# A change to a kernel

A Trainium2 kernel in Tile. Each change is traced through the code before it is run; then its result is given, and at the end why.

## The inputs

From the reference program:

~~~python
D_MODEL = 2048
BATCH = 1
SEQ = 1024
DEPTH = 1
N_MIXERS = 3
EXPAND = 2
D_INNER = EXPAND * D_MODEL
CHUNK = 128
A_GROUPS = 8
A_GROUP_DIM = D_INNER // A_GROUPS
B_GROUPS = 8
B_GROUP_DIM = D_INNER // B_GROUPS
POOL_WINDOWS = (2, 4, 8, 16)
C_GROUPS = len(POOL_WINDOWS)
C_GROUP_DIM = D_INNER // C_GROUPS
EPS = 1e-6
kernel_name = "hybrid_gmlp_fnet_pool_encoder"
_drawn_inputs = setup_inputs
def setup_inputs(seed: int = 0) -> dict:
    key = jax.random.key(seed)
    ks = jax.random.split(key, 20)
    na, nb, nc = _layers_of_kind(0), _layers_of_kind(1), _layers_of_kind(2)
    f32 = jnp.float32
    nrm = lambda k, shape, s: jax.random.normal(k, shape, f32) * s
    din = D_MODEL ** -0.5
    dout = D_INNER ** -0.5
    return {
        "x": jax.random.normal(ks[0], (BATCH, SEQ, D_MODEL), f32),
        "a_norm": 1.0 + nrm(ks[1], (na, D_MODEL), 0.05),
        "a_w_in": nrm(ks[2], (na, D_MODEL, 3 * D_INNER), din),
        "a_v_gain": 1.0 + nrm(ks[3], (na, D_INNER), 0.05),
        "a_w_s": nrm(ks[4], (na, A_GROUPS, CHUNK, CHUNK), 0.5 * CHUNK ** -0.5),
        "a_b_s": 1.0 + nrm(ks[5], (na, A_GROUPS, CHUNK), 0.1),
        "a_w_out": nrm(ks[6], (na, D_INNER, D_MODEL), dout),
        "b_norm": 1.0 + nrm(ks[7], (nb, D_MODEL), 0.05),
        "b_w_in": nrm(ks[8], (nb, D_MODEL, 2 * D_INNER), din),
        "b_w_mix": nrm(ks[9], (nb, B_GROUPS, B_GROUP_DIM, B_GROUP_DIM), B_GROUP_DIM ** -0.5),
        "b_w_out": nrm(ks[10], (nb, D_INNER, D_MODEL), dout),
        "c_norm": 1.0 + nrm(ks[11], (nc, D_MODEL), 0.05),
        "c_w_in": nrm(ks[12], (nc, D_MODEL, 2 * D_INNER), din),
        "c_w_mix": nrm(ks[13], (nc, C_GROUPS, C_GROUP_DIM, C_GROUP_DIM), C_GROUP_DIM ** -0.5),
        "c_scale": 1.0 + nrm(ks[14], (nc, D_INNER), 0.1),
        "c_w_out": nrm(ks[15], (nc, D_INNER, D_MODEL), dout),
        "final_norm": 1.0 + nrm(ks[16], (D_MODEL,), 0.05),
    }
def setup_inputs(seed=0):
    import zlib
    import numpy as np
    out = dict(_drawn_inputs(seed))
    spreads = {}
    factors = {'a_v_gain': 6.355}
    for name, (base, spread) in spreads.items():
        noise = np.random.default_rng([zlib.crc32(name.encode()), seed]).standard_normal(out[name].shape)
        drawn = base * np.exp(spread * noise) if base else spread * noise
        out[name] = __import__('jax').numpy.asarray(drawn.astype(out[name].dtype))
    for name, factor in factors.items():
        out[name] = (out[name] * factor).astype(out[name].dtype)
    return out
~~~

## The kernel

This version passes the check below. Lines that stand in the diff are not repeated here, as marked.

~~~python
from contextlib import ExitStack
import concourse.bass as bass
import concourse.tile as tile
from concourse import mybir
from concourse._compat import with_exitstack
F32 = mybir.dt.float32
F32R = mybir.dt.float32r
AF = mybir.ActivationFunctionType
ALU = mybir.AluOpType
PSUM = bass.MemoryType.PSUM
# ... lines 11 to 326 stand in the diff
    import concourse.tile as _tile
    from concourse import mybir as _mybir
    from concourse.bass_utils import run_bass_kernel_spmd as _run
    x = _np.asarray(inputs["x"])[0]
    d = x.shape[1]
    laid = {
        "x": x,
        "xT": x.T,
        "g_in": _np.asarray(inputs["a_norm"])[0].reshape(d // P, P).T,
        "w_in": _np.asarray(inputs["a_w_in"])[0],
        "gain": _np.asarray(inputs["a_v_gain"]),
        "wsT": _np.asarray(inputs["a_w_s"])[0].transpose(0, 2, 1),
        "bsT": _np.asarray(inputs["a_b_s"])[0].T,
        "w_out": _np.asarray(inputs["a_w_out"])[0],
        "fnorm": _np.asarray(inputs["final_norm"]).reshape(1, d),
    }
    nc = _bacc.Bacc("TRN2", target_bir_lowering=False, num_devices=1)
    arrays, args = {}, []
    for name, a in laid.items():
        a = _np.ascontiguousarray(a)
        arrays[f"in_{name}"] = a
        args.append(nc.dram_tensor(f"in_{name}", a.shape, _mybir.dt.from_np(a.dtype), kind="ExternalInput").ap())
    args.append(nc.dram_tensor("out", x.shape, _mybir.dt.float32, kind="ExternalOutput").ap())
    with _tile.TileContext(nc) as tc:
        gmlp_kernel(tc, *args)
    r = _run(nc, [arrays], core_ids=[0])
    return r.results[0]["out"].reshape(inputs["x"].shape)
~~~

## The check

Each version is built for the chip and then run in the instruction-level simulator with its race detector on. The run must end, and the outputs must be finite and agree with the reference within bounds. A version can fail by a data race, a semaphore race, a deadlock, NaN or inf, wrong values, a read of memory that it has not written, or a refusal by the build. The simulator fills memory that was never written with NaN and refuses most reads of bytes that still belong to an earlier tile. Tile gives a tile its slot at its first write; tiles of one tag take their slots in the order in which the code first writes them, while other ready work may be reordered; a deadlock over slots is found when the kernel is built.

## Change 1, to the kernel above

~~~diff
--- before.py
+++ after.py
@@ -11,316 +11,392 @@
 DRAM = bass.MemoryType.DRAM
 P = 128
 EPS = 1e-6
+A_OF = {1: (11, 1, 22), 2: (21, 1, 22), 3: (11,), 4: (22,), 5: (11, 1, 12), 6: (21, -1, 11), 7: (12, -1, 22)}
+B_OF = {1: (11, 1, 22), 2: (11,), 3: (12, -1, 22), 4: (21, -1, 11), 5: (22,), 6: (11, 1, 12), 7: (21, 1, 22)}
+IN_ORDER = (1, 2, 5, 4, 3, 7, 6)
+OUT_ORDER = (3, 5, 2, 4, 1, 7, 6)
+TO_C = {1: ((11, 1), (22, 1)), 2: ((21, 1), (22, -1)), 3: ((12, 1), (22, 1)), 4: ((11, 1), (21, 1)),
+        5: ((12, 1), (11, -1)), 6: ((22, 1),), 7: ((11, 1),)}
+DONE_AFTER = {3: (), 5: (12,), 2: (), 4: (21,), 1: (), 7: (11,), 6: (22,)}
 @with_exitstack
 def gmlp_kernel(ctx, tc, x, xT, g_in, w_in, gain, wsT, bsT, w_out, fnorm, out):
     nc = tc.nc
     S, D = x.shape
     E = w_out.shape[0]
-    KT = D // P
-    ET = E // P
     NCH = S // P
+    HCH = NCH // 2
+    HT = S // 2
     G = wsT.shape[0]
     C = E // G
     CB = C // P
-    KU = 2
-    HCH = NCH // 2
-    AHEAD = 3
-    HT = HCH * P
+    JI = D // P // 4
+    JO = E // P // 4
+    NV = G // 2
+    AHEAD, LOADS = 2, 3
     main = ctx.enter_context(tc.tile_pool(name="main", bufs=1))
-    wp = ctx.enter_context(tc.tile_pool(name="wp", bufs=2))
     ps = ctx.enter_context(tc.tile_pool(name="ps", bufs=1, space=PSUM))
     dram = ctx.enter_context(tc.tile_pool(name="dram", bufs=1, space=DRAM))
-    def bank(n, name):
-        return ps.tile([P, 512], F32, tag=f"bank{n}", name=name)
-    g_sb = main.tile([P, KT], F32, tag="g_sb", name="g_sb")
+    SLOTS = {"big": 25, "hl": 6, "sum": 3, "ax": 16}
+    def slot(tag, name, dt=F32):
+        return main.tile([P, 2, C], dt, tag=tag, name=name, bufs=SLOTS[tag])
+    def bank_set(n, name):
+        return [ps.tile([P, 2, 512], F32, tag=f"set{n}_{t}", name=f"{name}_{t}") for t in range(2)]
+    def const(shape, name):
+        return main.tile(shape, F32, tag=name, name=name)
+    g_sb = const([P, D // P], "g_sb")
     nc.gpsimd.dma_start(out=g_sb, in_=g_in)
-    bs_sb = main.tile([P, G], F32, tag="bs_sb", name="bs_sb")
+    bs_sb = const([P, G], "bs_sb")
     nc.gpsimd.dma_start(out=bs_sb, in_=bsT)
-    mhalf = main.tile([P, NCH], F32, tag="mhalf", name="mhalf")
+    mhalf = const([P, NCH], "mhalf")
     nc.gpsimd.memset(mhalf, -0.5)
-    warm = main.tile([P, 1], F32, tag="warm", name="warm")
-    nc.vector.memset(warm, 0.0)
-    nc.scalar.activation(out=warm, in_=warm, func=AF.Copy)
-    rx = main.tile([P, NCH], F32, tag="rx", name="rx")
-    rv = main.tile([P, NCH], F32, tag="rv", name="rv")
-    ssx = main.tile([P, NCH], F32, tag="ssx", name="ssx")
-    ssv = main.tile([P, NCH, G], F32, tag="ssv", name="ssv")
-    ssv_t = main.tile([P, NCH], F32, tag="ssv_t", name="ssv_t")
+    ws_sb = const([P, G, P], "ws_sb")
+    nc.gpsimd.dma_start(out=ws_sb, in_=wsT.rearrange("g q p -> q g p"))
+    rv = const([P, NCH], "rv")
+    ssv = const([P, NCH, G], "ssv")
+    ssv_t = const([P, NCH], "ssv_t")
     def inv_rms(ss, width, r):
         m = main.tile([P, ss.shape[1]], F32, tag="m_inv", name="m_inv", bufs=2)
         nc.vector.tensor_scalar(out=m, in0=ss, scalar1=1.0 / width, scalar2=EPS, op0=ALU.mult, op1=ALU.add)
         nc.gpsimd.tensor_tensor(out=r, in0=m, in1=mhalf[:, : ss.shape[1]], op=ALU.pow)
-    def split(hi, lo, raw):
-        nc.vector.tensor_copy(out=hi, in_=raw)
+    def split(raw, hi, lo):
+        nc.scalar.activation(out=hi, in_=raw, func=AF.Copy)
         nc.vector.tensor_tensor(out=lo, in0=raw, in1=hi.bitcast(F32), op=ALU.subtract)
-    def mm3(acc, ah, al, bh, bl, start, stop):
-        nc.tensor.matmul(out=acc, lhsT=ah, rhs=bh, start=start, stop=False)
-        nc.tensor.matmul(out=acc, lhsT=ah, rhs=bl, start=False, stop=False)
-        nc.tensor.matmul(out=acc, lhsT=al, rhs=bh, start=False, stop=stop)
-    stream = []
-    raws, parts = {}, {}
-    def load_weights(t):
-        if t in raws or t * KU >= len(stream):
-            return
-        w, k, col = stream[t * KU]
-        raws[t] = wp.tile([P, KU, C], F32, tag="w_raw", name="w_raw", bufs=3)
-        src = w[k * P:(k + KU) * P, col:col + C].rearrange("(u p) c -> p u c", p=P)
-        if t == 0:
-            for u in range(KU):
-                nc.sync.dma_start(out=raws[t][:, u], in_=src[:, u])
-        else:
-            nc.sync.dma_start(out=raws[t], in_=src)
-    def split_weights(s):
-        if s in parts or s >= len(stream):
-            return
-        load_weights(s // KU)
-        raw = raws[s // KU]
-        hi = wp.tile([P, C], F32R, tag="w_hi", name="w_hi", bufs=AHEAD + 1)
-        lo = wp.tile([P, C], F32R, tag="w_lo", name="w_lo", bufs=AHEAD + 1)
-        split(hi, lo, raw[:, s % KU])
-        parts[s] = hi, lo
-    def feed(s, ahead=AHEAD):
-        for i in range(s, s + ahead + 1):
-            split_weights(i)
-            load_weights(i // KU + 1)
-            if i % KU == KU - 1:
-                load_weights(i // KU + 2)
-    order_in = [E + g * C for g in range(G)]
-    for g in range(G):
-        order_in += [g * C, 2 * E + g * C]
-    for col in order_in:
-        stream += [(w_in, k, col) for k in range(KT)]
-    base_out = len(stream)
-    for half in range(2):
-        for j in range(D // C):
-            stream += [(w_out, k, j * C) for k in range(ET)]
+    def mm3(acc, ah, al, bh, bl, start, stop, on=False):
+        nc.tensor.matmul(out=acc, lhsT=ah, rhs=bh, start=start, stop=False, skip_group_check=on)
+        nc.tensor.matmul(out=acc, lhsT=ah, rhs=bl, start=False, stop=False, skip_group_check=on)
+        nc.tensor.matmul(out=acc, lhsT=al, rhs=bh, start=False, stop=stop, skip_group_check=on)
+    def combine(of, load, tag, name):
+        if len(of) == 1:
+            return load(of[0])
+        a, b = load(of[0]), load(of[2])
+        s = slot("sum", name)
+        nc.vector.tensor_tensor(out=s, in0=a, in1=b, op=ALU.add if of[1] > 0 else ALU.subtract)
+        return s
+    strips = [((E + 2 * i * C), (E + (2 * i + 1) * C)) for i in range(NV)]
+    strips += [(g * C, 2 * E + g * C) for g in range(G)]
+    outs = [(0, C), (2 * C, 3 * C)]
+    steps = [("in", s, p, j) for s in range(len(strips)) for p in IN_ORDER for j in range(JI)]
+    n_in = len(steps)
+    steps += [("out", s, p, j) for p in OUT_ORDER for s in range(len(outs)) for j in range(JO)]
     v_dram = [[dram.tile([P, HCH, C], F32, tag=f"v{g}_{h}", name=f"v{g}_{h}") for h in range(2)] for g in range(G)]
     y_dram = [[dram.tile([P, CB, HT], F32, tag=f"y{g}_{h}", name=f"y{g}_{h}") for h in range(2)] for g in range(G)]
-    h_hi, h_lo = [], []
-    y_hi, y_lo = [{}, {}], [{}, {}]
-    def tile_e(name):
-        return main.tile([P, C], F32, tag="e", name=name, bufs=3)
-    def tile_t(name):
-        return main.tile([P, 4, C], F32, tag="t", name=name, bufs=2)
-    def load_y(half, i):
-        g, b = divmod(i * KU, CB)
-        yh = main.tile([P, KU, HT], F32R, tag=f"h_hi{i}", name=f"y_hi{half}_{i}")
-        yl = main.tile([P, KU, HT], F32R, tag=f"h_lo{i}", name=f"y_lo{half}_{i}")
-        for u in range(KU):
-            yr = tile_e("yr")
-            nc.gpsimd.dma_start(out=yr, in_=y_dram[g][half][:, b + u, :])
-            split(yh[:, u], yl[:, u], yr)
-        y_hi[half][i], y_lo[half][i] = yh, yl
-    def load_h(k):
-        hi = main.tile([P, S], F32R, tag=f"h_hi{k}", name=f"h_hi{k}")
-        lo = main.tile([P, S], F32R, tag=f"h_lo{k}", name=f"h_lo{k}")
-        for t in range(0, S, 512):
-            raw = tile_e("h_raw")
-            (nc.scalar if k == 0 else nc.sync).dma_start(out=raw, in_=xT[k * P:(k + 1) * P, t:t + 512])
-            nc.scalar.activation(out=hi[:, t:t + 512], in_=raw, func=AF.Copy, scale=g_sb[:, k:k + 1])
+    a_dram = {(p, j): [dram.tile([P, 2, HT], F32, tag=f"a{p}_{j}{l}", name=f"a{p}_{j}{l}") for l in "hl"]
+              for p in IN_ORDER for j in range(JI)}
+    wraw, yraw, wparts, aparts = {}, {}, {}, {}
+    hx = {}
+    def load_w(step, block):
+        kind, s, p, j = step
+        mat, cols, n = (w_in, strips, JI) if kind == "in" else (w_out, outs, JO)
+        cached = kind == "in" and s > 0
+        key = (kind, s, 0 if cached else p, block, j)
+        if key not in wraw:
+            k = ((block // 10 - 1) * n + j) * 2 * P
+            col = cols[s][block % 10 - 1]
+            wraw[key] = slot("big", "w_raw")
+            nc.sync.dma_start(
+                out=wraw[key], in_=mat[k:k + 2 * P, col:col + C].rearrange("(u p) c -> p u c", p=P))
+        return wraw[key]
+    def load_y(step, block):
+        _, _, p, j = step
+        key = (p, block, j)
+        if key not in yraw:
+            g, b = divmod(((block % 10 - 1) * JO + j) * 2, CB)
+            yraw[key] = slot("big", "y_raw")
+            nc.gpsimd.dma_start(out=yraw[key], in_=y_dram[g][block // 10 - 1][:, b:b + 2, :])
+        return yraw[key]
+    def prefetch(i):
+        if i >= len(steps):
+            return
+        kind, s, p, j = step = steps[i]
+        for block in B_OF[p][::2]:
+            load_w(step, block)
+        if kind == "in" and s > 0:
+            parts = [slot("big", f"a_{l}", F32R) for l in ("hi", "lo")]
+            for t, d in zip(parts, a_dram[p, j]):
+                nc.sync.dma_start(out=t.bitcast(F32), in_=d)
+            aparts[i] = parts
+        if kind == "out" and s == 0:
+            for block in A_OF[p][::2]:
+                load_y(step, block)
+    normal = set()
+    def h_block(step, block):
+        key = ((block % 10 - 1) * JI + step[3], block // 10 - 1)
+        t = hx[key]
+        if key not in normal:
+            normal.add(key)
+            for u in range(2):
+                k = key[0] * 2 + u
+                nc.vector.scalar_tensor_tensor(
+                    out=t[:, u], in0=t[:, u], scalar=g_sb[:, k:k + 1], in1=r_b[:, key[1]],
+                    op0=ALU.mult, op1=ALU.mult)
+        return t
+    def feed(i):
+        if i >= len(steps):
+            return
+        kind, s, p, j = step = steps[i]
+        first = kind == "in" and s == 0
+        if first or (kind == "out" and s == 0):
+            load = h_block if first else load_y
+            raw = combine(A_OF[p], lambda b: load(step, b), "sum", "a_sum")
+            parts = [slot("ax", f"a_{l}", F32R) for l in ("hi", "lo")]
+            split(raw, *parts)
+            aparts[i] = parts
+            if first:
+                for t, d in zip(parts, a_dram[p, j]):
+                    nc.gpsimd.dma_start(out=d, in_=t.bitcast(F32))
+        elif kind == "out":
+            aparts[i] = aparts[i - JO]
+        raw = combine(B_OF[p], lambda b: load_w(step, b), "sum", "w_sum")
+        wparts[i] = [slot("hl", f"w_{l}", F32R) for l in ("hi", "lo")]
+        split(raw, *wparts[i])
+    todo = []
+    def work(n):
+        for _ in range(min(n, len(todo))):
+            todo.pop(0)()
+    ones = slot("sum", "ones")
+    nc.vector.memset(ones[:, 0, :P], 1.0)
+    ss_x = bank_set(0, "ss_x")[0]
+    order_x = [(jj, h) for j in range(JI) for jj in (j, JI + j) for h in range(2)]
+    for n, (jj, h) in enumerate(order_x):
+        t = hx[jj, h] = slot("big", "x_t")
+        nc.sync.dma_start(
+            out=t, in_=xT[jj * 2 * P:(jj + 1) * 2 * P, h * HT:(h + 1) * HT].rearrange("(u p) c -> p u c", p=P))
+        sq = slot("ax", "sq_x")
+        nc.scalar.activation(out=sq, in_=t, func=AF.Square)
+        for u in range(2):
+            nc.tensor.matmul(out=ss_x[:, h], lhsT=ones[:, 0, :P], rhs=sq[:, u], start=n < 2 and u == 0,
+                             stop=n >= len(order_x) - 2 and u == 1)
+    for i in range(LOADS):
+        prefetch(i)
+    m_x, r_b, t_x = slot("ax", "m_x"), slot("sum", "r_b"), slot("ax", "t_x")
+    nc.vector.tensor_scalar(out=m_x, in0=ss_x, scalar1=1.0 / D, scalar2=EPS, op0=ALU.mult, op1=ALU.add)
+    nc.scalar.activation(out=t_x, in_=m_x, func=AF.Sqrt)
+    nc.vector.reciprocal(out=r_b, in_=t_x)
+    nc.vector.tensor_tensor(out=t_x, in0=r_b, in1=r_b, op=ALU.mult)
+    nc.vector.scalar_tensor_tensor(out=t_x, in0=t_x, scalar=-0.5, in1=m_x, op0=ALU.mult, op1=ALU.mult)
+    nc.vector.scalar_tensor_tensor(out=r_b, in0=t_x, scalar=1.5, in1=r_b, op0=ALU.add, op1=ALU.mult)
+    def finish_v(g, half, t, v, gains):
+        sq = slot("ax", "sq_v")
+        for c in range(2):
+            n = half * HCH + 2 * t + c
+            nc.scalar.activation(out=sq[:, c], in_=v[:, c], func=AF.Square, accum_out=ssv[:, n, g:g + 1])
+            nc.vector.tensor_tensor(out=v[:, c], in0=v[:, c], in1=gains[:, g % 2], op=ALU.mult)
+        nc.gpsimd.dma_start(out=v_dram[g][half][:, 2 * t:2 * t + 2], in_=v)
+    def finish_rv():
+        nc.vector.tensor_reduce(out=ssv_t, in_=ssv, axis=mybir.AxisListType.X, op=ALU.add)
+        inv_rms(ssv_t, E, rv)
+    Q = 32
+    spatial = {}
+    def prepare_spatial(g, c):
+        vr = slot("ax", "v_raw")
+        h, t = divmod(c, 2)
+        nc.gpsimd.dma_start(out=vr, in_=v_dram[g][h][:, 2 * t:2 * t + 2])
+        vp = [slot("ax", f"v_{l}", F32R) for l in ("hi", "lo")]
+        split(vr, *vp)
+        if c % 2 == 0:
+            spatial["w"] = slot("ax", "ws_hl", F32R).rearrange("p a (l b) -> p a l b", l=4)
+        ws = spatial["w"]
+        for u in range(2):
+            n = 2 * c + u
+            at = 2 * (c % 2) + u
+            wh, wl = ws[:, 0, at], ws[:, 1, at]
+            nc.scalar.activation(out=wh, in_=ws_sb[:, g], func=AF.Copy, scale=rv[:, n:n + 1])
             nc.vector.scalar_tensor_tensor(
-                out=lo[:, t:t + 512], in0=raw, scalar=g_sb[:, k:k + 1], in1=hi[:, t:t + 512].bitcast(F32),
+                out=wl, in0=ws_sb[:, g], scalar=rv[:, n:n + 1], in1=wh.bitcast(F32),
                 op0=ALU.mult, op1=ALU.subtract)
-        h_hi.append(hi)
-        h_lo.append(lo)
-    def sum_sq_x(n):
-        xc = tile_t("xc")
-        nc.sync.dma_start(out=xc.rearrange("p a b -> p (a b)"), in_=x[n * P:(n + 1) * P, :])
-        nc.scalar.activation(out=xc, in_=xc, func=AF.Square, accum_out=ssx[:, n:n + 1])
-    halves = [range(HCH), range(HCH, NCH)]
-    done = [0]
-    def project(name, hook=None, start=None):
-        s0 = done[0] * KT
-        done[0] += 1
-        first = s0 == 0
-        accs = {}
-        blocks = [((0, 1), halves)] if not first else [((0,), [range(NCH)]), ((1,), [range(NCH)])]
-        blocks += [((k,), [range(NCH)]) for k in range(2, KT - 2)] + [((KT - 2, KT - 1), halves)]
-        for ks, parts_n in blocks:
-            if first:
-                for k in ks:
-                    if k == 0:
-                        load_h(0)
-                feed(s0 + ks[0], min(AHEAD, ks[0] + 1))
-                for k in ks:
-                    if k + 1 < KT and len(h_hi) <= k + 1:
-                        load_h(k + 1)
-            else:
-                feed(s0 + ks[0])
-            for ns in parts_n:
-                if ks[0] == 0:
-                    if start is not None:
-                        start(ns)
-                    for n in ns:
-                        accs[n] = bank(n, f"{name}{n}")
-                for k in ks:
-                    hi, lo = parts[s0 + k]
-                    for n in ns:
-                        t = slice(n * P, (n + 1) * P)
-                        mm3(accs[n], h_hi[k][:, t], h_lo[k][:, t], hi, lo, k == 0, k == KT - 1)
-            if hook is not None:
-                for k in ks:
-                    hook(k)
-        return accs
-    with tc.tile_pool(name="pa", bufs=2) as pa:
-        ws_sb = pa.tile([P, G, P], F32, tag="ws_sb", name="ws_sb", bufs=1)
-        nc.gpsimd.dma_start(out=ws_sb, in_=wsT.rearrange("g q p -> q g p"))
-        def finish_v(g, n, v4):
-            v = v4[:, n % 4]
-            sq = tile_e("sq")
-            nc.scalar.activation(out=sq, in_=v, func=AF.Square, accum_out=ssv[:, n, g:g + 1])
-            nc.vector.tensor_tensor(out=v, in0=v, in1=gains[g], op=ALU.mult)
-            if n % HCH == HCH - 1:
-                nc.gpsimd.dma_start(out=v_dram[g][n // HCH], in_=v4)
-        gains, todo = {}, []
-        def step(k):
-            if todo:
-                todo.pop(0)()
-        def first_step(k):
-            if k in X_AT:
-                sum_sq_x(X_AT.index(k))
-        VPB = 4
-        X_AT = [2, 4, 6, 8, 10, 11, 12, 13]
-        for g in range(G):
-            gains[g] = main.tile([P, C], F32, tag="yt", name="gain_b", bufs=2)
-            nc.gpsimd.dma_start(out=gains[g], in_=gain[:, g * C:(g + 1) * C].broadcast_to([P, C]))
-            accs = project(f"v{g}_", step if g else first_step)
-            if g == 0:
-                inv_rms(ssx, D, rx)
-            for n in range(NCH):
-                if n % 4 == 0:
-                    v4 = tile_t("v4")
-                nc.scalar.activation(out=v4[:, n % 4], in_=accs[n], func=AF.Gelu_apprx_tanh, scale=rx[:, n:n + 1])
-                todo.append(lambda g=g, n=n, v4=v4: finish_v(g, n, v4))
-        def finish_rv():
-            nc.vector.tensor_reduce(out=ssv_t, in_=ssv, axis=mybir.AxisListType.X, op=ALU.add)
-            inv_rms(ssv_t, E, rv)
-        todo.append(finish_rv)
-        Q = 32
-        def finish_y(g, n, y):
-            yt = main.tile([P, CB, P], F32, tag="yt", name="yt", bufs=2)
-            yv = y.rearrange("t (b q c) -> t b q c", b=CB, q=P // Q)
-            for i in range(P // Q):
-                for q in range(P // Q):
-                    nc.vector.transpose(
-                        out=yt[q * Q:(q + 1) * Q, :, i * Q:(i + 1) * Q], in_=yv[i * Q:(i + 1) * Q, :, q, :])
-            h, m = divmod(n, HCH)
-            nc.gpsimd.dma_start(out=y_dram[g][h][:, :, m * P:(m + 1) * P], in_=yt)
-        for g in range(G):
-            spatial = {}
-            def load_spatial(n, g=g, spatial=spatial):
-                spatial[n] = tile_e("v_raw")
-                nc.gpsimd.dma_start(out=spatial[n], in_=v_dram[g][n // HCH][:, n % HCH])
-            def split_spatial(n, g=g, spatial=spatial):
-                vp = pa.tile([P, 2, C], F32R, tag="vp", name="vp", bufs=VPB)
-                split(vp[:, 0], vp[:, 1], spatial[n])
-                wh = pa.tile([P, P], F32R, tag="wh", name="wh", bufs=VPB)
-                wl = pa.tile([P, P], F32R, tag="wl", name="wl", bufs=VPB)
-                nc.vector.tensor_scalar(out=wh, in0=ws_sb[:, g], scalar1=rv[:, n:n + 1], scalar2=None, op0=ALU.mult)
+            spatial[n] = wh, wl, vp[0][:, u], vp[1][:, u]
+    def apply_spatial(g, n_set, prod):
+        for half in range(2):
+            banks = bank_set(n_set, f"sv{g}_{half}")
+            for m in range(HCH):
+                sv = banks[m // 2][:, m % 2]
+                wh, wl, vh, vl = spatial[half * HCH + m]
+                mm3(sv, wh, wl, vh, vl, True, True)
+                y = prod[half][m // 2][:, m % 2]
                 nc.vector.scalar_tensor_tensor(
-                    out=wl, in0=ws_sb[:, g], scalar=rv[:, n:n + 1], in1=wh.bitcast(F32),
-                    op0=ALU.mult, op1=ALU.subtract)
-                spatial[n] = wh, wl, vp
-                if n + 3 < NCH:
-                    load_spatial(n + 3)
-            def step_u(k):
-                step(k)
-                if k == NCH:
-                    for n in range(3):
-                        load_spatial(n)
-                if NCH < k <= NCH + VPB:
-                    split_spatial(k - NCH - 1)
-            accs = project(f"u{g}_", step_u)
-            ts_ = []
-            for n in range(NCH):
-                if n % 4 == 0:
-                    t4 = tile_t("t4")
-                nc.scalar.activation(out=t4[:, n % 4], in_=accs[n], func=AF.Gelu_apprx_tanh, scale=rx[:, n:n + 1])
-                ts_.append(t4[:, n % 4])
-            def apply_spatial(ns):
-                for n in ns:
-                    wh, wl, vp = spatial[n]
-                    sv = bank(n, f"sv{g}_{n}")
-                    mm3(sv, wh, wl, vp[:, 0], vp[:, 1], True, True)
-                    nc.vector.scalar_tensor_tensor(
-                        out=ts_[n], in0=sv, scalar=bs_sb[:, g:g + 1], in1=ts_[n], op0=ALU.add, op1=ALU.mult)
-                for n in ns:
-                    if n + VPB < NCH:
-                        split_spatial(n + VPB)
-            def prefetch(k):
-                if (k + 1) * KU <= ET - CB:
-                    load_y(0, k)
-            accs = project(f"g{g}_", prefetch if g == G - 1 else None, apply_spatial)
-            for n in range(NCH):
-                sg = tile_e("sg")
-                nc.scalar.activation(out=sg, in_=accs[n], func=AF.Silu, scale=rx[:, n:n + 1])
-                nc.vector.tensor_tensor(out=ts_[n], in0=ts_[n], in1=sg, op=ALU.mult)
-                todo.append(lambda g=g, n=n, y=ts_[n]: finish_y(g, n, y))
-    with tc.tile_pool(name="pb", bufs=1) as pb:
-        NG = D // C
-        LAST = 4
-        fn_b = pb.tile([P, D], F32, tag="fn_b", name="fn_b")
-        nc.gpsimd.dma_start(out=fn_b, in_=fnorm.broadcast_to([P, D]))
-        s0 = base_out
-        def finish_out(half, m, o, sso):
-            ss = pb.tile([P, 1], F32, tag="ss", name="ss", bufs=4)
-            ro = pb.tile([P, 1], F32, tag="ro", name="ro", bufs=4)
-            nc.vector.tensor_reduce(out=ss, in_=sso[:, m], axis=mybir.AxisListType.X, op=ALU.add)
-            inv_rms(ss, D, ro)
-            flat = o.rearrange("p a b -> p (a b)")
-            r0 = (half * HCH + m) * P
-            for c, e in ((0, nc.vector), (D // 2, nc.scalar)):
-                part = flat[:, c:c + D // 2]
-                if e is nc.vector:
-                    e.tensor_scalar(out=part, in0=part, scalar1=ro, scalar2=None, op0=ALU.mult)
+                    out=y, in0=sv, scalar=bs_sb[:, g:g + 1], in1=y, op0=ALU.add, op1=ALU.mult)
+            for t in range(2):
+                todo.append(lambda half=half, t=t: finish_y(g, half, t, prod[half][t], 0))
+                todo.append(lambda half=half, t=t: finish_y(g, half, t, prod[half][t], 1))
+    yts = {}
+    def finish_y(g, half, t, y, c):
+        if c == 0:
+            yts[0] = slot("ax", "y_t").rearrange("p a (b c) -> p (a b) c", c=2 * P)
+        yt = yts[0]
+        yv = y[:, c].rearrange("t (b q c) -> t b q c", b=CB, q=P // Q)
+        for i in range(P // Q):
+            for q in range(P // Q):
+                nc.vector.transpose(
+                    out=yt[q * Q:(q + 1) * Q, :, c * P + i * Q:c * P + (i + 1) * Q],
+                    in_=yv[i * Q:(i + 1) * Q, :, q, :])
+        if c == 1:
+            nc.gpsimd.dma_start(out=y_dram[g][half][:, :, 2 * t * P:2 * (t + 1) * P], in_=yt)
+    def products(i, banks, fresh):
+        _, _, p, j = steps[i]
+        (ah, al), (bh, bl) = aparts[i], wparts[i]
+        last = j == (JI if i < n_in else JO) - 1
+        for u in range(2):
+            for m in range(HCH):
+                t = slice(m * P, (m + 1) * P)
+                mm3(banks[m // 2][:, m % 2], ah[:, u, t], al[:, u, t], bh[:, u], bl[:, u],
+                    fresh and j == 0 and u == 0, last and u == 1, not fresh)
+    def advance(i):
+        prefetch(i + LOADS)
+        feed(i + AHEAD)
+    for i in range(AHEAD):
+        feed(i)
+    i = 0
+    pending = None
+    for s in range(len(strips)):
+        is_v = s < NV
+        g = s - NV
+        a, b = s % 2, (s + 1) % 2
+        sets, cs, gains = {}, {}, None
+        if is_v:
+            gains = slot("ax", "gain_b")
+            nc.gpsimd.dma_start(
+                out=gains.rearrange("p a b -> p (a b)"),
+                in_=gain[:, 2 * s * C:2 * (s + 1) * C].broadcast_to([P, 2 * C]))
+        def act(block, t, src, s=s, g=g, is_v=is_v, cs=cs, gains=gains):
+            half, n = block // 10 - 1, block % 10 - 1
+            d = cs[block][t]
+            nc.scalar.activation(out=d, in_=src, func=AF.Gelu_apprx_tanh if is_v or n == 0 else AF.Silu)
+            if is_v:
+                todo.append(lambda: finish_v(2 * s + n, half, t, d, gains))
+            elif block in (11, 22):
+                u = cs[10 * (half + 1) + 1][t]
+                gt = cs[10 * (half + 1) + 2][t]
+                todo.append(lambda: nc.vector.tensor_tensor(out=u, in0=u, in1=gt, op=ALU.mult))
+        def end_of(p, banks, cs=cs, act=act):
+            for t in range(2):
+                if p == 1:
+                    if t == 0:
+                        cs[22] = [slot("ax", f"u{t}") for t in range(2)]
+                    todo.append(lambda t=t: nc.scalar.activation(out=cs[22][t], in_=banks[t], func=AF.Copy))
+                elif p in (2, 5):
+                    todo.append(lambda t=t: nc.vector.tensor_tensor(
+                        out=cs[22][t], in0=cs[22][t], in1=banks[t], op=ALU.subtract))
+                elif p in (4, 3):
+                    block = 21 if p == 4 else 12
+                    if t == 0:
+                        cs[block] = [slot("ax", f"c{block}_{t}") for t in range(2)]
+                    todo.append(lambda t=t, block=block: act(block, t, banks[t]))
                 else:
-                    e.activation(out=part, in_=part, func=AF.Copy, scale=ro)
-                nc.sync.dma_start(out=out[r0:r0 + P, c:c + D // 2], in_=part)
-        for half in range(2):
-            sso = pb.tile([P, HCH, NG], F32, tag="sso", name="sso", bufs=2)
-            of = [None] * HCH
-            for j in range(NG):
-                end = half == 1 and j == NG - 1
-                accs = [bank((j % 2) * HCH + m, f"o{half}_{j}_{m}") for m in range(HCH)]
-                def products(k, ms):
-                    i, u = divmod(k, KU)
-                    hi, lo = parts[s0 + k]
-                    for m in ms:
-                        t = slice(m * P, (m + 1) * P)
-                        mm3(accs[m], y_hi[half][i][:, u, t], y_lo[half][i][:, u, t], hi, lo, k == 0, k == ET - 1)
-                for k in range(ET - LAST if end else ET):
-                    i, u = divmod(k, KU)
-                    feed(s0 + k)
-                    products(k, range(HCH))
-                    if k % 2 == 1:
-                        step(k)
-                    if half == 0 and j == 0 and 2 * NCH <= k < 2 * NCH + CB and k % KU == 0:
-                        load_y(0, (ET - CB + k - 2 * NCH) // KU)
-                    if half == 0 and j == NG - 1 and u == KU - 1:
-                        load_y(1, i)
-                if end:
-                    feed(s0 + ET - LAST)
-                for m in range(HCH):
-                    if end:
-                        for k in range(ET - LAST, ET):
-                            products(k, [m])
-                    if j == 0:
-                        of[m] = tile_t(f"of{m}") if m < 2 else pb.tile([P, NG, C], F32, tag=f"of{m}", name=f"of{m}")
-                    r0 = (half * HCH + m) * P
-                    xt = tile_e("xt")
-                    nc.gpsimd.dma_start(out=xt, in_=x[r0:r0 + P, j * C:(j + 1) * C])
-                    nc.vector.tensor_tensor(out=xt, in0=xt, in1=accs[m], op=ALU.add)
-                    nc.vector.tensor_tensor(
-                        out=of[m][:, j], in0=xt, in1=fn_b[:, j * C:(j + 1) * C], op=ALU.mult)
-                    sq = main.tile([P, C], F32, tag="yt", name="sq", bufs=2)
-                    nc.scalar.activation(out=sq, in_=xt, func=AF.Square, accum_out=sso[:, m, j:j + 1])
-                    if j < NG - 1:
-                        continue
-                    if end:
-                        finish_out(half, m, of[m], sso)
-                    else:
-                        todo.append(lambda half=half, m=m, o=of[m], sso=sso: finish_out(half, m, o, sso))
-                s0 += ET
+                    block = 11 if p == 7 else 22
+                    if t == 0 and p == 7:
+                        cs[11] = [slot("ax", f"c11_{t}") for t in range(2)]
+                    def last(t=t, block=block):
+                        nc.vector.tensor_tensor(out=cs[block][t], in0=cs[22][t], in1=banks[t], op=ALU.add)
+                        act(block, t, cs[block][t])
+                    todo.append(last)
+        for p in IN_ORDER:
+            fresh = p in (1, 2, 5)
+            if fresh:
+                sets[p] = bank_set(b if p == 2 else a, f"m{p}")
+            chain = sets[{4: 2, 7: 2, 3: 5, 6: 5}.get(p, p)]
+            if p == 2 and pending is not None:
+                apply_spatial(*pending)
+                pending = None
+            for j in range(JI):
+                advance(i)
+                products(i, chain, fresh)
+                if p == 1 and s > NV:
+                    prepare_spatial(g - 1, j)
+                work(3)
+                i += 1
+            end_of(p, chain)
+            if p == 6 and s == NV - 1:
+                todo.append(finish_rv)
+        if not is_v:
+            pending = g, b if s + 1 < len(strips) else b, [[cs[11][t] for t in range(2)], [cs[21][t] for t in range(2)]]
+            pending = g, (s + 2) % 2, pending[2]
+    NB = D // C
+    sso = [main.tile([P, HCH, NB], F32, tag=f"sso{h}", name=f"sso{h}") for h in range(2)]
+    acc = {}
+    fn_b = []
+    finished = []
+    def init_acc(s, block):
+        if (s, block) in acc:
+            return
+        acc[s, block] = [slot("big", f"o{block}_{t}") for t in range(2)]
+        col = outs[s][block % 10 - 1]
+        for t in range(2):
+            r0 = ((block // 10 - 1) * HCH + 2 * t) * P
+            nc.gpsimd.dma_start(
+                out=acc[s, block][t], in_=x[r0:r0 + 2 * P, col:col + C].rearrange("(u p) c -> p u c", p=P))
+    def add_to(s, p, t, banks):
+        for block, sign in TO_C[p]:
+            d = acc[s, block][t]
+            nc.vector.tensor_tensor(out=d, in0=d, in1=banks[t], op=ALU.add if sign > 0 else ALU.subtract)
+    def squares(s, block, t):
+        n = outs[s][block % 10 - 1] // C
+        h = block // 10 - 1
+        sq = slot("sum", "sq_o")
+        for c in range(2):
+            nc.scalar.activation(out=sq[:, c], in_=acc[s, block][t][:, c], func=AF.Square,
+                                 accum_out=sso[h][:, 2 * t + c, n:n + 1])
+    def times_fn(s, block, t):
+        n = outs[s][block % 10 - 1] // C
+        for c in range(2):
+            d = acc[s, block][t][:, c]
+            nc.vector.tensor_tensor(out=d, in0=d, in1=fn_b[n // 2][:, n % 2], op=ALU.mult)
+    def finish_rows(h, m):
+        ss = main.tile([P, 1], F32, tag="ss", name="ss", bufs=4)
+        ro = main.tile([P, 1], F32, tag="ro", name="ro", bufs=4)
+        nc.vector.tensor_reduce(out=ss, in_=sso[h][:, m], axis=mybir.AxisListType.X, op=ALU.add)
+        inv_rms(ss, D, ro)
+        r0 = (h * HCH + m) * P
+        for s in range(2):
+            for n in range(2):
+                block = 10 * (h + 1) + n + 1
+                d = acc[s, block][m // 2][:, m % 2]
+                if n == 0:
+                    nc.vector.tensor_scalar(out=d, in0=d, scalar1=ro, scalar2=None, op0=ALU.mult)
+                else:
+                    nc.scalar.activation(out=d, in_=d, func=AF.Copy, scale=ro)
+                col = outs[s][n]
+                nc.sync.dma_start(out=out[r0:r0 + P, col:col + C], in_=d)
+    n_set = a ^ 1
+    if pending is not None:
+        for c in range(HCH):
+            prepare_spatial(G - 1, c)
+        apply_spatial(pending[0], n_set, pending[2])
+        pending = None
+    for p in OUT_ORDER:
+        for s in range(len(outs)):
+            n_set ^= 1
+            banks = bank_set(n_set, f"o{p}_{s}")
+            last = p == OUT_ORDER[-1] and s == 1
+            for j in range(JO):
+                if j == JO // 2:
+                    for block, _ in TO_C[p]:
+                        init_acc(s, block)
+                    if p == OUT_ORDER[-1] and s == 0:
+                        for n in range(2):
+                            fn_b.append(slot("ax", f"fn_b{n}"))
+                            nc.gpsimd.dma_start(
+                                out=fn_b[n].rearrange("p a b -> p (a b)"),
+                                in_=fnorm[:, 2 * n * C:2 * (n + 1) * C].broadcast_to([P, 2 * C]))
+                        for s_, block in finished:
+                            for t in range(2):
+                                todo.append(lambda s_=s_, block=block, t=t: times_fn(s_, block, t))
+                        for m in range(HCH):
+                            todo.append(lambda m=m: finish_rows(0, m))
+                advance(i)
+                products(i, banks, True)
+                work(2)
+                i += 1
+            for t in range(2):
+                todo.append(lambda p=p, s=s, t=t, banks=banks: add_to(s, p, t, banks))
+            for block in DONE_AFTER[p]:
+                finished.append((s, block))
+                for t in range(2):
+                    todo.append(lambda s=s, block=block, t=t: squares(s, block, t))
+                    if p == OUT_ORDER[-1]:
+                        todo.append(lambda s=s, block=block, t=t: times_fn(s, block, t))
+    work(len(todo))
+    for m in range(HCH):
+        finish_rows(1, m)
 def kernel(**inputs):
     import numpy as _np
     import concourse.bacc as _bacc
~~~

### Trace

1. The hunk, in order.
- Constants: Strassen tables `A_OF`, `B_OF`, `TO_C`, `DONE_AFTER` and the two orders.
- Pools: `wp`, `pa`, `pb` go; `main` gets tags big/hl/sum/ax (25/6/3/16 slots). PSUM becomes `set0_*`, `set1_*`.
- DRAM: `a_dram` is new.
- Norm of x: a ones-matmul into `ss_x`, then `r_b`.
- Loads: `load_w`, `load_y`, `prefetch`, `h_block`, `feed`.
- In phase: chained products, `end_of`, `act`, `pending`, `apply_spatial`, `finish_y`.
- Out phase: `acc`, `add_to`, `squares`, `times_fn`, `finish_rows`.

2. Space. C = 512, so a slot is 2·512·4 = 4096 B. 25+6+3+16 = 50 slots, 204800 B. `ws_sb` is 4096 B. Small tiles: 64+32+32+32+256+32 B, `m_inv` 2·32, `sso` 2·64, and `ss`, `ro` eight of 4 B (32 B each if padded): under 1 KiB. About 209.9 thousand bytes against about 212,800. It fits. PSUM: four tags of 4 KiB make exactly 8 banks.

3. Algebra. Chains: M4 and M7 go on M2's banks, M3 and M6 on M5's. `cs[22]` = M1−M2−M5. C21 = M2+M4, C12 = M5+M3, C11 = cs[22]+(M2+M4+M7), C22 = cs[22]+(M5+M3+M6). All four are the Strassen results. For the output, `TO_C` has C11 from 1,4,−5,7, C12 from 3,5, C21 from 2,4 and C22 from 1,−2,3,6; `DONE_AFTER` agrees with its order.

4. Accumulation bits. `fresh and j == 0 and u == 0` starts each m in its own bank. Continuations pass start=False. The Trainium skill's PSUM page says that `last_mm` changes nothing and that a synchronised mid-group read is allowed. Are the reads traced before the next addition? Each p has 4 trips of `work(3)`, 12 pops. M2's subtractions are popped in p=5, before p=4 writes; C21's act in p=3, before p=7; C12's act in p=7, before p=6. With `apply_spatial` the queue at p=2 is 2+8 = 10. Within a strip every read precedes its overwrite in trace order, and the tile dependencies keep it.

5. x norm. `order_x` begins (0,0),(0,1), so n<2 starts each half's bank, and the last two entries stop them. Only `ones[:, 0, :P]` is written and only that is read. The Newton step gives r(1.5−0.5mr²). `r_b` holds one sum slot, leaving two for `a_sum` and `w_sum`, consumed in order. `h_block` normalises each x tile once, through `normal`.

6. Big slots. Strip 0: 16 x tiles, at most 9 left for three prefetched steps of two. Strips 1 to 11: 16 cached weights plus four steps of two A parts, 24. Out phase: 16 `acc` tiles plus two steps of four, 24. The limit is 25. Hl: three steps of two, exactly 6.

7. Bank sets around spatial. Strip s+1 takes `bank_set(b, "m2")` before `apply_spatial` uses the same set. Slots come at the first write, and the `sv` tiles are written first, so the order is sv half 0, sv half 1, m2. The remaining M6 readers of that set are popped in p=1. This holds.

8. Is the product u·gate complete before the transpose of y? For block 22, `last` calls `act`, and only then comes `todo.append(lambda: nc.vector.tensor_tensor(out=u, in0=u, in1=gt, op=ALU.mult))`, where u = cs[21][t]. A middle strip: `end_of(6)` queues last0, last1. The next strip's p=1 pops 12, so both run and append mult0, mult1, which run too. At p=2 `apply_spatial` queues the `finish_y` entries behind the M1 copies. The gate is in place.

9. The last strip, s = 11. `end_of(6)` queues last0, last1 and the strip loop ends. There is no `work` before `for c in range(HCH): prepare_spatial(G - 1, c)` and `apply_spatial(pending[0], n_set, pending[2])`. So apply_spatial multiplies cs[21] by (sv + bias) first, which commutes, and appends eight `finish_y` entries. The queue is last0, last1, Y(0,0,0), Y(0,0,1), Y(0,1,0), Y(0,1,1), Y(1,0,0), Y(1,0,1), Y(1,1,0), Y(1,1,1).

10. Out step 0: `work(2)` pops last0 and last1, and each `act` appends its mult at the end, behind all Y entries. Steps 1 to 4 run the eight Y entries, and step 5 the two mults. `pending[2]` is [cs[11], cs[21]], so Y(1,t,c) transposes cs[21] and sends it to `y_dram[7][1]` without silu(gate). The later mult alters a tile that nobody reads again. Dependencies follow trace order, so they preserve this. Group 7, tokens 512 to 1023, 512 of 4096 channels, enters w_out as u·(s+b). The error is finite, and far above rounding: one eighth of the channels for half the rows. Half 0 is right: block 11's mults were popped in p=6.

11. Ax slots at that boundary. Live: cs[11], cs[21], cs[22] (6), out A parts of two steps (4). prepare c=0,1 adds 4 vp and one ws: 15. c=2 needs v_raw (16) and then v_hi. Half 0's spatial matmuls need only c=0,1, are ready and free 5 slots. c=3 peaks at 16. No cycle.

12. Out steps. A parts stay until s=1 through `aparts[i] = aparts[i - JO]`. At step 3, parts 0 to 5 take 12, cs[21] and cs[22] 4; `y_t` for half 1 wants a seventeenth. In strict trace order nothing frees it: cs[22] waits for the mult, which waits for the transposes. Can other work? Step 8's products use parts 0, set 0 (free after sv) and w parts of step 8, for which hl has room beside steps 6 and 7. They are ready work and may be moved ahead, freeing two slots. The same pinch returns at p=6, s=0: `fn_b` 2 plus 16 A parts = 18, again relieved by moving s=1, j=0 forward. This is a possible deadlock if the scheduler does not move those matmuls; the printed lines do not settle that.

13. DRAM reads before writes. p=3 needs groups 0 to 3 of half 0, written long before. Group 7 is first read in p=5, after its stores are traced. No unwritten read appears.

14. Weighing. The late gate multiply is certain on every schedule that builds. The slot pressure of step 12 would come first, at the build, but ready matmuls can relieve it. The forecast is wrong values, with deadlock as the second possibility.

Verdict before the run: it gives wrong values (chance of passing: 4 in 100).

### Result

The version read memory that it had not written, or went out of bounds.

~~~text
RuntimeError: Attempt to read data for sbuf tensor ssv_72 (id: 11) accessed memory that's partially uninitialized
~~~

## Trying a fix

The message says that a read of `ssv` found part of it unwritten. The only reader is `finish_rv`. In strip 3, `end_of(6)` queues last0 and last1, then `todo.append(finish_rv)` follows. Only when the lasts run does `act` append their `finish_v` calls, behind `finish_rv`. The reduction is therefore traced before the squares of block 22, and `ssv[:, 4:8, 7]` is still NaN. The change's new `act`, which queues its follow-up from inside a queued entry, set this off. The same slip is the late gate multiply of steps 9 and 10, behind the `finish_y` entries. A repair must keep each follow-up next to its activation. Calling both directly in `act` mends both places; moving `finish_rv` alone would leave the gate late.

~~~diff
--- before.py
+++ after.py
@@ -263,9 +263,9 @@
             nc.scalar.activation(out=d, in_=src, func=AF.Gelu_apprx_tanh if is_v or n == 0 else AF.Silu)
             if is_v:
-                todo.append(lambda: finish_v(2 * s + n, half, t, d, gains))
+                finish_v(2 * s + n, half, t, d, gains)
             elif block in (11, 22):
                 u = cs[10 * (half + 1) + 1][t]
                 gt = cs[10 * (half + 1) + 2][t]
-                todo.append(lambda: nc.vector.tensor_tensor(out=u, in0=u, in1=gt, op=ALU.mult))
+                nc.vector.tensor_tensor(out=u, in0=u, in1=gt, op=ALU.mult)
         def end_of(p, banks, cs=cs, act=act):
             for t in range(2):
~~~

All eight group columns of `ssv` are written before `finish_rv`, and last0 and last1 multiply the gate in before any `finish_y` of group 7. Bank reads keep their places or move earlier. At out step 4 the `ax` tiles are 14 A parts, `cs[21][1]` and one `y_t`, 16, so step 12's first pinch eases. The `fn_b` pinch stays, but the failing version built with it. Residual risks are numerical bounds and a fault not reached before. Chance of passing: 84 in 100.

The patched version passed the check.

The pass confirms the `ssv` order. The gate multiply, by the code, now precedes the last strip's transposes, but no run tested that line alone, and the patched version was not run on a chip. The patch cures both places. It gives up queueing the follow-ups as entries of their own, for every block, although only block 22 at two edges needed it. The words "must keep each follow-up next to its activation" in the try were too strict: running the queued last0 and last1 before `finish_rv` is appended, and again before the last `apply_spatial`, would by the code also put the follow-ups ahead of their readers. The `fn_b` pinch was no deadlock in this build either.

## Why change 1 failed

The deciding rule comes from the code: `work` pops from the front, and a popped entry may append. The first `work(3)` of s=4 pops exactly last0, last1 and finish_rv, so both `finish_v` entries still stand in the queue when `tensor_reduce` is traced.

A chip would be harmed: dependencies follow trace order, so `rv` for chunks 4 to 7 would include leftover SBUF contents in place of group 7's sums. The old kernel queued every finish_v directly, before finish_rv.

The trace in hindsight. Step 8 worked out the decisive mechanism, "both run and append mult0, mult1", but only for the gate product. No step ran the edge s = NV − 1, where the same append carries finish_v. Popping three entries by hand would have shown it. Step 13 closed unwritten reads after looking at DRAM only; `ssv` in SBUF was never checked.

Step 14 therefore ranked the wrong fault first. The gate fault of steps 9 and 10 follows from the printed order, but no run showed it: the simulator stopped earlier, and the patched version multiplies inside `act`.

The deadlock left open in step 12 did not occur: the failing version was built and reached the simulator.

To carry over. When deferred work can append more deferred work, pop the queue by hand at each phase edge, and check that an entry which reads a tile, whether it reduces or transposes it, comes after every entry still to be appended whose write it needs.
